# A change to a kernel

A Trainium2 kernel in raw Bass. Each change is traced through the code before it is run; then its result is given, and at the end why.

## The inputs

From the reference program:

~~~python
D_MODEL = 1024
BATCH = 1
SEQ = 512
DEPTH = 1
ATT_HEADS = 8
ATT_KV_HEADS = 2
ATT_HEAD_DIM = 64
ATT_GROUP = ATT_HEADS // ATT_KV_HEADS
ATT_WIDTH = ATT_HEADS * ATT_HEAD_DIM
ATT_KV_WIDTH = ATT_KV_HEADS * ATT_HEAD_DIM
WINDOW = 128
ATT_BLOCK = 128
DN_HEADS = 4
DN_HEAD_DIM = 128
DN_WIDTH = DN_HEADS * DN_HEAD_DIM
CONV_WIDTH = 4
DN_CHUNK = 64
D_MIX = ATT_WIDTH + DN_WIDTH
IN_SPLITS = (ATT_WIDTH, ATT_KV_WIDTH, ATT_KV_WIDTH, 3 * DN_WIDTH, DN_HEADS, DN_HEADS, DN_WIDTH)
D_IN_PROJ = ATT_WIDTH + 2 * ATT_KV_WIDTH + 4 * DN_WIDTH + 2 * DN_HEADS
PEER_HEADS = 8
N_KEYS = 128
N_EXPERTS = N_KEYS * N_KEYS
PEER_QDIM = 128
PEER_HALF = PEER_QDIM // 2
PEER_TOPK = 16
PEER_TOKEN_BLOCK = 128
EPS = 1e-6
kernel_name = "hybrid_swa_sink_gdn_peer_block"
_drawn_inputs = setup_inputs
def setup_inputs(seed: int = 0) -> dict:
    key = jax.random.key(seed)
    ks = jax.random.split(key, 20)
    L = DEPTH
    nrm = jax.random.normal
    dt = jnp.exp(jax.random.uniform(ks[9], (L, DN_HEADS), minval=jnp.log(1e-3), maxval=jnp.log(1e-1)))
    return {
        "x": nrm(ks[0], (BATCH, SEQ, D_MODEL), jnp.float32),
        "norm_mix_g": 1.0 + 0.02 * nrm(ks[1], (L, D_MODEL), jnp.float32),
        "w_in": nrm(ks[2], (L, D_MODEL, D_IN_PROJ), jnp.float32) * D_MODEL ** -0.5,
        "att_q_norm_g": 1.0 + 0.02 * nrm(ks[3], (L, ATT_HEAD_DIM), jnp.float32),
        "att_k_norm_g": 1.0 + 0.02 * nrm(ks[4], (L, ATT_HEAD_DIM), jnp.float32),
        "att_sinks": nrm(ks[5], (L, ATT_HEADS), jnp.float32),
        "att_out_norm_g": 1.0 + 0.02 * nrm(ks[6], (L, ATT_WIDTH), jnp.float32),
        "dn_conv_w": nrm(ks[7], (L, CONV_WIDTH, 3 * DN_WIDTH), jnp.float32) * CONV_WIDTH ** -0.5,
        "dn_a_log": jnp.log(jax.random.uniform(ks[8], (L, DN_HEADS), minval=1.0, maxval=16.0)),
        "dn_dt_bias": dt + jnp.log(-jnp.expm1(-dt)),
        "dn_out_norm_g": 1.0 + 0.02 * nrm(ks[10], (L, DN_HEAD_DIM), jnp.float32),
        "w_out": nrm(ks[11], (L, D_MIX, D_MODEL), jnp.float32) * D_MIX ** -0.5,
        "norm_ffn_g": 1.0 + 0.02 * nrm(ks[12], (L, D_MODEL), jnp.float32),
        "peer_w_q": nrm(ks[13], (L, D_MODEL, PEER_HEADS * PEER_QDIM), jnp.float32) * D_MODEL ** -0.5,
        "peer_sub_keys": nrm(ks[14], (L, PEER_HEADS, 2, N_KEYS, PEER_HALF), jnp.float32) * PEER_HALF ** -0.5,
        "peer_u": nrm(ks[15], (L, N_EXPERTS, D_MODEL), jnp.float32) * D_MODEL ** -0.5,
        "peer_v": nrm(ks[16], (L, N_EXPERTS, D_MODEL), jnp.float32) * D_MODEL ** -0.5,
    }
def setup_inputs(seed=0):
    import zlib
    import numpy as np
    out = dict(_drawn_inputs(seed))
    spreads = {}
    factors = {'att_q_norm_g': 4.441,
     'att_k_norm_g': 5.587,
     'att_sinks': 3.416,
     'att_out_norm_g': 4.938,
     'dn_out_norm_g': 7.314,
     'norm_ffn_g': 8.0,
     'peer_w_q': 4.865,
     'peer_sub_keys': 4.872,
     'peer_u': 5.362,
     'peer_v': 4.868}
    for name, (base, spread) in spreads.items():
        noise = np.random.default_rng([zlib.crc32(name.encode()), seed]).standard_normal(out[name].shape)
        drawn = base * np.exp(spread * noise) if base else spread * noise
        out[name] = jnp.asarray(drawn.astype(out[name].dtype))
    for name, factor in factors.items():
        out[name] = (out[name] * factor).astype(out[name].dtype)
    return out
~~~

## The kernel

This version passes the check below. Parts that the changes do not touch are left out, as marked.

~~~python
from contextlib import ExitStack
import concourse.bass as bass
from concourse import mybir
P = 128
T = 512
TB = T // P
D = 1024
KD = D // P
EPS = 1e-6
HD = 64
NH = 8
NKV = 2
# ... lines 13 to 26 left out
PH = 8
NK = 128
HALF = 64
TOPK = 16
HA = PH * TOPK
PAIRS = [(0, 1, 16), (1, 1, 8), (2, 1, 5), (3, 1, 4), (4, 1, 3), (5, 3, 2), (8, 8, 1)]
# ... lines 33 to 43 stand in the diff
F32R = mybir.dt.float32r
U32 = mybir.dt.uint32
ALU = mybir.AluOpType
# ... lines 47 to 49 left out
    def link(ins):
        count[0] += 1
        ins.then_inc(sem, 1)
        eng.wait_ge(sem, count[0])
    return link
class Banks:
    def __init__(self, banks, done, taken):
        self.banks, self.done, self.taken = banks, done, taken
        self.names, self.consumer = [], []
    def add(self, name, consumer):
        self.names.append(name)
        self.consumer.append(consumer)
    def n(self, name):
        return self.names.index(name)
    def bank(self, name):
        return self.banks[self.n(name) % len(self.banks)]
# ... lines 66 to 78 left out
class Memory:
    def __init__(self, nc):
        self.nc, self.live = nc, {}
    def take(self, name, shape, dt=F32, at_end=False):
        size = 4
        for n in shape[1:]:
            size *= n
        size = -(-size // 64) * 64
        at = -(-self.nc.sbuf_base // 64) * 64
        gaps = []
        for a, b in sorted(self.live.values()) + [(self.nc.sbuf_usable_end // 64 * 64, 0)]:
            if a - at >= size:
                gaps.append((at, a - size))
            at = max(at, b)
        assert gaps, (name, size, self.live)
        at = gaps[-1][1] if at_end else gaps[0][0]
        self.live[name] = (at, at + size)
        return self.nc.alloc_sbuf_tensor_at(name, shape, dt, offset=at)
    def over(self, name, shape, under, dt=F32, at=0):
        return self.nc.alloc_sbuf_tensor_at(name, shape, dt, offset=self.live[under][0] + at)
# ... lines 99 to 105 left out
        def sb(name, shape, dt=F32):
            t = self.take(name, shape, dt)
            ctx.callback(self.drop, name)
            return t
        return sb
def build_masks(nc, m, pool, made):
    link = chain(pool, made, [0])
    link(nc.gpsimd.memset(m.ident[:], 0.0))
    link(nc.gpsimd.affine_select(out=m.ident[:], in_=m.ident[:], compare_op=ALU.not_equal, fill=1.0,
                                 base=0, pattern=[[-1, P]], channel_multiplier=1))
# ... lines 116 to 140 left out
        link(nc.gpsimd.affine_select(out=v, in_=v, compare_op=ALU.is_ge, fill=0.0, base=0,
                                     pattern=[[-s, P // s], [0, s]], channel_multiplier=1))
        link(nc.gpsimd.affine_select(out=v, in_=v, compare_op=ALU.is_ge, fill=0.0, base=s - 1,
                                     pattern=[[s, P // s], [0, s]], channel_multiplier=-1))
# ... lines 145 to 147 left out
def input_projection(nc, m, ps, sem, x, norm_mix_g, w_in, conv_w, a_log, dt_bias, q_norm_g, k_norm_g):
# ... lines 149 to 169 left out
    banks = Banks(ps, done, {"act": sem("proj_by_act"), "dve": sem("proj_by_dve")})
    first = [("xT", 0), ("xT", 1), ("tokens", 0), ("xT", 2), ("tokens", 1), ("xT", 3), ("tokens", 2), ("tokens", 3)]
    for what, b in first:
        if what == "xT":
# ... lines 174 to 199 left out
    with ExitStack() as ctx:
        sb = m.mem.local(ctx)
# ... lines 202 to 226 left out
        with nc.Block() as block:
            @block.sync
            def _(sp):
# ... lines 230 to 235 left out
                for b in range(TB):
                    sp.dma_start(xs[:, b, :], xv[b]).then_inc(x_in[b], 16)
                    if b == 0:
                        sp.dma_start(gain[:], norm_mix_g[0:1, :].broadcast_to([P, D])).then_inc(g_in, 16)
# ... lines 240 to 243 left out
                sp.dma_start(alog[:], a_log[0:1, :].broadcast_to([P, DN])).then_inc(small_in, 16)
                sp.dma_start(dtb[:], dt_bias[0:1, :].broadcast_to([P, DN])).then_inc(small_in, 16)
                sp.dma_start(qg[:], q_norm_g[0:1, :].broadcast_to([P, HD])).then_inc(small_in, 16)
                sp.dma_start(kg[:], k_norm_g[0:1, :].broadcast_to([P, HD])).then_inc(small_in, 16)
# ... lines 248 to 250 left out
            def _(pool):
# ... lines 252 to 264 left out
                link(nc.gpsimd.tensor_tensor(ssd[:], ssd[:], m.neg_half[:, 0:1].unsqueeze(2)
                                             .broadcast_to([P, 2 * DN, TB]), ALU.pow))
# ... lines 267 to 270 left out
                nc.gpsimd.tensor_tensor(ssa[:], ssa[:], m.neg_half[:, 0:1].unsqueeze(2)
                                        .broadcast_to([P, TB, NH + NKV]), ALU.pow).then_inc(att_pow, 1)
            @block.scalar
            def _(act):
# ... lines 275 to 372 left out
            def _(dve):
# ... lines 374 to 476 left out
            def _(pe):
# ... lines 478 to 549 left out
def prepare_mixers(nc, m, ps, sem, sinks, att_out_g, w_att_in, w_out):
# ... lines 551 to 560 left out
    banks = Banks(ps[0:5], done, {"act": sem("prep_by_act"), "dve": sem("prep_by_dve")})
# ... lines 562 to 584 left out
    with ExitStack() as ctx:
        sb = m.mem.local(ctx)
# ... lines 587 to 606 left out
        with nc.Block() as block:
            @block.sync
            def _(sp):
                sp.dma_start(snk[:], sinks[0:1, :].broadcast_to([P, NH])).then_inc(small_in, 16)
                sp.dma_start(ag[:], att_out_g[0:1, :].broadcast_to([P, ATT])).then_inc(small_in, 16)
# ... lines 612 to 617 left out
            def _(pe):
# ... lines 619 to 736 left out
            def _(act):
# ... lines 738 to 787 left out
            def _(pool):
# ... lines 789 to 818 left out
            def _(dve):
# ... lines 820 to 915 left out
def recurrence(nc, m, ps, sem, wa_in, w_out_in, w_q_in, w_out, w_q, dn_out_g, x):
# ... lines 917 to 920 left out
    banks = Banks(ps[4:8], filled, {"dve": sem("fill_by_dve")})
# ... lines 922 to 934 left out
    with ExitStack() as ctx:
        sb = m.mem.local(ctx)
# ... lines 937 to 950 left out
        with nc.Block() as block:
            @block.sync
            def _(sp):
                sp.dma_start(dg[:], dn_out_g[0:1, :].broadcast_to([P, DH])).then_inc(dg_in, 16)
# ... lines 955 to 963 left out
            def _(pe):
# ... lines 965 to 1014 left out
            def _(dve):
                link = chain(dve, vlink, [0])
                def z_gain(b):
                    link(nc.vector.tensor_tensor(r4(m.z[:, b, :]), r4(m.z[:, b, :]),
                                                 dg[:].unsqueeze(1).broadcast_to([P, DN, DH]), ALU.mult))
# ... lines 1020 to 1022 left out
                def o_norm(b):
                    dve.wait_ge(o_pow, b + 1)
                    link(nc.vector.tensor_tensor(r4(ot[:, b, :]), r4(ot[:, b, :]),
                                                 oss[:, b, :].unsqueeze(2).broadcast_to([P, DN, DH]), ALU.mult))
# ... lines 1027 to 1080 left out
            def _(pool):
                link = chain(pool, plink, [0])
                for b in range(TB):
                    pool.wait_ge(o_ss, b + 1)
                    link(nc.gpsimd.tensor_scalar(oss[:, b, :], oss[:, b, :], 1.0 / DH, EPS, ALU.mult, ALU.add))
                    nc.gpsimd.tensor_tensor(oss[:, b, :], oss[:, b, :], m.neg_half[:, 0:1].broadcast_to([P, DN]),
                                            ALU.pow).then_inc(o_pow, 1)
            @block.scalar
            def _(act):
# ... lines 1090 to 1107 left out
class Selection:
    PARTS = 13
    def __init__(self, nc, sem, mem, scores, sgate, sidx):
# ... lines 1111 to 1116 left out
        self.iota = mem.take("rt_iota_row", [P, NK])
        def part_of(name, shape, dt=F32):
            t = mem.over(name, shape, "selection", dt, 4 * at[0])
# ... lines 1120 to 1124 left out
        self.top = part_of("top", [P, 2, PH, TOPK])
        self.idx = part_of("top_index", [P, 2, PH, TOPK], U32)
        self.idxf = part_of("top_index_f", [P, 2, PH, TOPK])
        self.step = part_of("index_steps", [P, 2, PH, TOPK])
        self.cand = part_of("sums", [P, PH, NPAIR])
        self.best = part_of("best", [P, PH, TOPK])
        self.pos = part_of("best_place", [P, PH, TOPK], U32)
        self.posf = part_of("best_place_f", [P, PH, TOPK])
        self.packed = part_of("packed", [P, HA])
        self.words = part_of("packed_words", [P, HA], U32)
        self.words2 = part_of("packed_low", [P, HA], U32)
        self.column = part_of("pair_column", [P, HA])
        self.small = part_of("rt_small", [P, 3, HA])
        self.zsum = part_of("rt_z", [P, PH])
        self.row0 = part_of("row_starts", [P, TOPK])
        self.rowd = part_of("row_lengths", [P, TOPK])
        assert at[0] <= 3 * D
        self.wide = mem.over("selectors", [P, HA, TOPK], "mix", F32, 4 * D)
    def link(self, dve):
        return chain(dve, self.links, self.linked)
    def rows(self, off, r, w):
        return self.cand[:, :, off:off + r * w].rearrange("p h (r w) -> p h r w", w=w)
    def first(self, a, r, w):
        return self.top[:, 0, :, a:a + r].unsqueeze(3).broadcast_to([P, PH, r, w])
    def second(self, r, w):
        return self.top[:, 1, :, 0:w].unsqueeze(2).broadcast_to([P, PH, r, w])
    def bc(self, ap, n):
        return ap.broadcast_to([P, PH, n])
    def flat(self, t):
        return t[:].rearrange("p h a -> p (h a)")
    def constants(self, pool):
        self.nc.gpsimd.iota(self.iota[:], pattern=[[1, NK]], base=0, channel_multiplier=0,
                            allow_small_or_imprecise_dtypes=True)
        at, before = 0, 0
        for a, r, w in PAIRS:
            for i in range(r):
                self.nc.gpsimd.memset(self.row0[:, a + i:a + i + 1], float(at))
                t = self.nc.gpsimd.memset(self.rowd[:, a + i:a + i + 1], float(at - before))
                at, before = at + w, at
        t.then_inc(self.consts, 1)
    def exps(self, act, b):
        act.wait_ge(self.subbed, b + 1)
        self.nc.scalar.activation(self.best[:], self.best[:], ACT.Exp).then_inc(self.exped, 1)
    def part(self, dve, b, part):
        nc, link = self.nc, self.link(dve)
        s1, s2 = self.scores[:, b, 0], self.scores[:, b, 1]
        if part == 0:
            for h in range(PH):
                nc.vector.max(self.top[:, 0, h, 0:8], s1[:, h, :])
            for h in range(PH):
                t = nc.vector.max(self.top[:, 1, h, 0:8], s2[:, h, :])
            link(t)
        elif part in (1, 2):
            q, s = part - 1, (s1, s2)[part - 1]
            for h in range(PH):
                nc.vector.max_index(self.idx[:, q, h, 0:8], self.top[:, q, h, 0:8], s[:, h, :])
            for h in range(PH):
# ... lines 1182 to 1184 left out
        elif part == 3:
            for q, s in ((0, s1), (1, s2)):
                for h in range(PH):
                    t = nc.vector.max(self.top[:, q, h, 8:16], s[:, h, :])
            link(t)
        elif part == 4:
            for q, s in ((0, s1), (1, s2)):
                for h in range(PH):
# ... lines 1193 to 1197 left out
        elif part == 5:
# ... lines 1199 to 1203 left out
            for h in range(PH):
                t = nc.vector.max(self.best[:, h, 0:8], self.cand[:, h, :])
            link(t)
            for h in range(PH):
                t = nc.vector.max_index(self.pos[:, h, 0:8], self.best[:, h, 0:8], self.cand[:, h, :])
            link(t)
            for h in range(PH):
# ... lines 1211 to 1213 left out
        elif part == 6:
            for h in range(PH):
                t = nc.vector.max(self.best[:, h, 8:16], self.cand[:, h, :])
            link(t)
            for h in range(PH):
                t = nc.vector.max_index(self.pos[:, h, 8:16], self.best[:, h, 8:16], self.cand[:, h, :])
            link(nc.vector.tensor_copy(self.zsum[:].unsqueeze(2), self.best[:, :, 0:1]))
            nc.vector.tensor_tensor(self.best[:], self.best[:], self.bc(self.zsum[:].unsqueeze(2), TOPK),
                                    ALU.subtract).then_inc(self.subbed, 1)
        elif part == 7:
            nc.vector.tensor_copy(self.posf[:], self.pos[:])
            link(nc.vector.tensor_copy(self.idxf[:], self.idx[:]))
            nc.vector.tensor_copy(self.step[:, :, :, 0:1], self.idxf[:, :, :, 0:1])
            link(nc.vector.tensor_tensor(self.step[:, :, :, 1:], self.idxf[:, :, :, 1:], self.idxf[:, :, :, :TOPK - 1],
                                         ALU.subtract))
            nc.vector.scalar_tensor_tensor(self.step[:, 0], self.step[:, 0], 64.0,
                                           self.rowd[:].unsqueeze(1).broadcast_to([P, PH, TOPK]),
                                           ALU.mult, ALU.add)
# ... lines 1232 to 1241 stand in the diff
            nc.vector.tensor_scalar(self.words2[:], self.words[:], 63, None, ALU.bitwise_and)
            link(nc.vector.tensor_scalar(self.words[:], self.words[:], 6, None, ALU.logical_shift_right))
            nc.vector.tensor_copy(self.small[:, 0, :], self.words[:])
            link(nc.vector.tensor_copy(self.column[:], self.words2[:]))
            link(nc.vector.tensor_tensor(self.column[:], self.flat(self.posf), self.column[:], ALU.subtract))
        elif part == 10:
            link(nc.vector.tensor_tensor(self.wide[:], self.column[:].unsqueeze(2).broadcast_to([P, HA, TOPK]),
                                         self.iota[:, 0:TOPK].unsqueeze(1).broadcast_to([P, HA, TOPK]),
                                         ALU.is_ge))
        elif part == 12:
            nc.vector.tensor_reduce(self.small[:, 2, :], self.wide[:], AX, ALU.add)
# ... lines 1253 to 1255 left out
            out = (self.small[:, 1, :] if b else self.sgate).rearrange("p (h a) -> p h a", h=PH)
            t = nc.vector.tensor_tensor(out, self.best[:], self.bc(self.zsum[:].unsqueeze(2), TOPK), ALU.mult)
            if b:
                t.then_inc(self.pairs_ready, 1)
            else:
                link(nc.vector.scalar_tensor_tensor(self.column[:], self.small[:, 0, :], float(NK), self.small[:, 2, :],
                                                    ALU.mult, ALU.add))
                link(nc.vector.tensor_copy(self.sidx, self.column[:]))
def output_projection(nc, m, ps, sem, w_out_in, w_q_in, early_u_in, u_t, norm_ffn_g, w_q, keys, h_dram, sel):
# ... lines 1265 to 1268 left out
    banks = Banks(ps, done, {"act": sem("out_by_act"), "dve": sem("out_by_dve")})
# ... lines 1270 to 1276 left out
    for g in plan:
        if g[0] == "xT":
            for half in range(2):
                banks.add(g + (half,), "dve")
        elif g[0] == "s":
            for hh in range(2):
                for p in range(2):
                    banks.add(("s", g[1], p, hh), "dve" if p else "act")
        else:
            banks.add(g, ("act", "dve")[g[2] % 2] if g[0] == "q" else "dve")
    def k4(ap):
        return ap.rearrange("p (k t) -> p k t", k=4)
    def part(t, b, half):
        return t[:, 4 * half:4 * half + 4, b * P:(b + 1) * P]
    with ExitStack() as ctx:
        sb = m.mem.local(ctx)
# ... lines 1293 to 1298 left out
        kt = m.mem.over("sub_keys", [P, PH, NK], "ffn_gain")
        raw = [m.w_raw[0][:, KO:], m.w_raw[1][:, KO:], m.w_raw[0][:, 0:KO], m.w_raw[1][:, 0:KO]]
        qT = m.mem.over("qT", [P, PH, T], "mixT_split")
        xn = m.mix
        with nc.Block() as block:
            @block.sync
            def _(sp):
                sp.dma_start(gain[:], norm_ffn_g[0:1, :].broadcast_to([P, D])).then_inc(g_in, 16)
# ... lines 1307 to 1310 left out
                for i in range(2):
                    sp.dma_start(m.u_raw[i], u_t[NK - EARLY + i]).then_inc(early_u_in[i], 16)
                sp.wait_ge(normed, TB)
                sp.dma_start(kt[:], keys.rearrange("p (h n) -> p h n", h=PH)).then_inc(k_in, 16)
# ... lines 1315 to 1318 left out
            def _(pe):
# ... lines 1320 to 1353 left out
                def key_scores(b):
# ... lines 1355 to 1357 left out
                    for hh in range(2):
                        for p in range(2):
                            banks.wait_free(pe, ("s", b, p, hh))
                        for h in range(4):
                            for p in range(2):
                                v = slice(p * HALF, (p + 1) * HALF)
                                t = nc.tensor.matmul(banks.bank(("s", b, p, hh))[:, h * NK:(h + 1) * NK],
# ... lines 1365 to 1382 left out
            def _(act):
# ... lines 1384 to 1395 left out
                def x_high(b):
                    for half in range(2):
                        banks.wait_full(act, ("xT", b, half))
                        nc.scalar.activation(part(m.xh, b, half), k4(banks.bank(("xT", b, half))[:]),
                                             ACT.Copy).then_inc(x_hi, 1)
                def query_out(th, j):
                    g = ("q", th, j)
                    banks.wait_full(act, g)
                    nc.scalar.activation(qT[:, 2 * j:2 * j + 2, th * TH:(th + 1) * TH],
                                         banks.bank(g)[:].rearrange("p (e t) -> p e t", e=2),
                                         ACT.Copy).then_inc(banks.taken["act"], 1)
# ... lines 1407 to 1430 left out
                split_w(5)
                query_out(0, 0)
# ... lines 1433 to 1443 stand in the diff
                link = chain(pool, plink, [0])
                for b in range(TB):
# ... lines 1446 to 1450 left out
            def _(dve):
# ... lines 1452 to 1464 left out
                def x_low(b):
                    for half in range(2):
                        dve.wait_ge(x_hi, 2 * b + half + 1)
                        nc.vector.tensor_tensor(part(m.xl, b, half), k4(banks.bank(("xT", b, half))[:]),
                                                part(m.xh, b, half).bitcast(F32),
                                                ALU.subtract).then_inc(banks.taken["dve"], 1)
                def query_out(th, j):
                    g = ("q", th, j)
                    banks.wait_full(dve, g)
                    nc.vector.tensor_copy(qT[:, 2 * j:2 * j + 2, th * TH:(th + 1) * TH],
                                          banks.bank(g)[:].rearrange("p (e t) -> p e t", e=2)
                                          ).then_inc(banks.taken["dve"], 1)
# ... lines 1477 to 1511 left out
                query_out(0, 1)
                query_out(0, 3)
                scores_out(0)
                scores_out(1)
# ... lines 1516 to 1527 stand in the diff
    def __init__(self, nc, sem, slots, xn0, sidx, sgate, table, take):
        self.nc, self.slots, self.xn0, self.sidx, self.sgate, self.table = nc, slots, xn0, sidx, sgate, table
        self.landed = [sem(f"pair_rows{i}") for i in range(len(slots))]
        self.dots, self.gelus, self.coefs, self.summed = (sem(n) for n in (
# ... lines 1532 to 1536 left out
    def slot(self, k):
        return self.slots[k % len(self.slots)]
    def cols(self, g):
        return slice(GRP4 * (g % 2), GRP4 * (g % 2) + GRP4)
    def fetch(self, pool, k):
        n = len(self.slots)
# ... lines 1543 to 1546 left out
    def dot(self, dve, k):
        n = len(self.slots)
# ... lines 1549 to 1552 left out
    def gelu(self, act, g):
        act.wait_ge(self.dots, GRP4 * (g + 1))
        self.nc.scalar.activation(self.g[:, self.cols(g)], self.s[:, self.cols(g)], ACT.Gelu).then_inc(self.gelus, 1)
    def add(self, dve, k):
        g, at = k // GRP4, k % (2 * GRP4)
        if k % GRP4 == 0:
            dve.wait_ge(self.gelus, g + 1)
            self.nc.vector.tensor_tensor(self.c[:, self.cols(g)], self.g[:, self.cols(g)],
                                         self.sgate[:, GRP4 * g:GRP4 * (g + 1)], ALU.mult).then_inc(self.coefs, 1)
            dve.wait_ge(self.coefs, g + 1)
        if k >= 2:
            dve.wait_ge(self.summed, k - 1)
        total = self.sums[:, k % 2, :]
        self.nc.vector.scalar_tensor_tensor(total, self.slot(k)[:, D:], self.c[:, at:at + 1], total,
                                            ALU.mult, ALU.add).then_inc(self.summed, 1)
    def vector_steps(self, dve, steps):
        for what, k in steps:
            (self.dot if what == "dot" else self.add)(dve, k)
    def scalar_steps(self, act, steps):
        for what, k in steps:
            if what == "dot" and k % GRP4 == GRP4 - 1:
                self.gelu(act, k // GRP4)
def pair_steps(rates):
    todo = [(what, GRP4 * g + i) for g in range(HA // GRP4) for what in ("dot", "add") for i in range(GRP4)]
    places, at, due = [], 0, 0.0
    for rate in rates:
        due += rate
        here = []
        while at < len(todo) and due >= 1.0:
            what, k = todo[at]
            if what == "add" and k % GRP4 == 0 and ("dot", k + GRP4 - 1) in here:
                break
            here.append(todo[at])
            at, due = at + 1, due - 1.0
        places.append(here)
    places[-1] = places[-1] + todo[at:]
    return places
def routing(nc, m, ps, sem, u_in, next_u, u_t, v_rows, gates, gelus, pairs_of_0, steps, sel, nxt):
# ... lines 1591 to 1594 left out
    banks = Banks(ps, done, {"act": sem("rt_by_act"), "dve": sem("rt_by_dve")})
# ... lines 1596 to 1600 left out
    NB_ = len(BATCHES)
    LAST = 4
    FIRST = EARLY - NB_ - LAST
# ... lines 1604 to 1620 stand in the diff
        banks.add(("up", n), "act")
        if n == SMALL_1:
            banks.add(("small", 1), "dve")
    for n, (b, k) in enumerate(BATCHES):
        banks.add(("up", early(n)), "act")
# ... lines 1626 to 1629 left out
    for n in range(EARLY - LAST, EARLY):
        banks.add(("up", n), "act")
    with ExitStack() as ctx:
        sb = m.mem.local(ctx)
        stage = sb("gate_stage", [P, 2, NK // GJ, ST, GJ])
        oj = m.mem.over("onehot_j", [P, RING, BT, NK], "onehots")
        oi = m.mem.over("onehot_i", [P, RING, BT, NK], "onehots", F32, 4 * RING * BT * NK)
        og = sb("onehot_gated", [P, RING, BT, NK])
        smallT = sb("rt_smallT", [P, 2, 3, P])
        small, iota = sel.small, sel.iota
        u_raw = m.u_raw
        uh, ul = m.u_split[:, 0:2, :], m.u_split[:, 2:4, :]
        ge = m.early_gelu
# ... lines 1643 to 1649 left out
        with nc.Block() as block:
            @block.sync
            def _(sp):
                def load_u(n):
                    if n >= NU:
                        sp.wait_ge(u_lo, n - NU + 1)
                    if n < EARLY:
                        sp.dma_start(u_raw[n % NU], u_t[NK - EARLY + n]).then_inc(u_in[n % NU], 16)
                    else:
                        sp.dma_start(u_raw[n % NU], u_t[n - EARLY]).then_inc(next_u[n % NU], 16)
                for n in range(2, FIRST + NU):
                    load_u(n)
                for n, (b, k) in enumerate(BATCHES):
# ... lines 1663 to 1669 left out
                    if n == 2 * NBT:
                        banks.wait_full(sp, ("small", TB - 1))
                        for i in range(len(m.v_raw)):
                            sp.dma_start(m.v_raw[i], v_rows[i]).then_inc(nxt.v_in[i], 16)
                for half in range(2):
                    sp.wait_ge(stored[half], 16 * (TD // ST // 2))
                sp.dma_start(m.gates_0, gates[0]).then_inc(nxt.g_in[0], 16)
                for n in range(EARLY - LAST + NU, EARLY + NU):
                    load_u(n)
            @block.gpsimd
            def _(pool):
                for n in range(1, FIRST):
                    pool.wait_ge(u_hi, n + 1)
                    if n == 1:
# ... lines 1684 to 1690 stand in the diff
                def up(n):
                    g = ("up", n)
                    banks.wait_free(pe, g)
                    pe.wait_ge(u_lo, n + 1)
                    q = n % 2
                    for k in range(KD):
                        w = slice(k * P, (k + 1) * P)
                        nc.tensor.matmul(banks.bank(g)[:, 0:TD], uh[:, q, w], m.xh[:, k, P:], start=(k == 0), stop=False)
                        nc.tensor.matmul(banks.bank(g)[:, 0:TD], uh[:, q, w], m.xl[:, k, P:], start=False, stop=False)
                        t = nc.tensor.matmul(banks.bank(g)[:, 0:TD], ul[:, q, w], m.xh[:, k, P:], start=False,
                                             stop=(k == KD - 1))
                    t.then_inc(done, 1)
                def pairs(b):
                    banks.wait_free(pe, ("small", b))
                    pe.wait_ge(sel.pairs_ready, b)
# ... lines 1706 to 1709 left out
                for n in range(FIRST):
                    up(n)
                    if n == SMALL_1:
                        pairs(1)
                for n, (b, k) in enumerate(BATCHES):
                    up(early(n))
                    pe.wait_ge(oj_ready, n + 1)
                    for i in range(BT // 4):
# ... lines 1718 to 1720 left out
                        for q in range(4):
                            t = nc.tensor.matmul(banks.bank(g)[:, q * NK:(q + 1) * NK],
# ... lines 1723 to 1727 left out
                for n in range(EARLY - LAST, EARLY):
                    up(n)
            @block.scalar
            def _(act):
                def split_u(n):
                    if n < EARLY:
                        act.wait_ge(u_in[n % NU], 16 * (n // NU + 1))
                    else:
                        act.wait_ge(next_u[n % NU], 16)
                    if n >= 2:
                        banks.wait_full(act, ("up", n - 2))
                    nc.scalar.activation(uh[:, n % 2, :], u_raw[n % NU], ACT.Copy).then_inc(
# ... lines 1740 to 1752 stand in the diff
                    wait_products(act, n)
                    for t in range(BT):
                        ins = nc.scalar.activation(og[:, slot(b, k), t, :], oi[:, slot(b, k), t, :], ACT.Copy,
# ... lines 1756 to 1770 left out
                                             banks.bank(g)[:].rearrange("p (t g j) -> p t g j", t=4, j=GJ),
                                             ACT.Copy).then_inc(banks.taken["act"], 1)
                split_u(0)
# ... lines 1774 to 1781 stand in the diff
                        pairs_of_0.scalar_steps(act, steps[n - 2 * NBT - 1])
                    if n:
                        evict(n - 1)
                    for b in sub_at:
                        if n == sub_at[b] + 2:
                            sel.exps(act, b)
                evict(NB_ - 1)
                pairs_of_0.scalar_steps(act, steps[NBT - 1])
                for n in range(EARLY - LAST, EARLY):
                    gelu(n)
            @block.vector
            def _(dve):
# ... lines 1794 to 1800 left out
                def one_hot(out, n, q):
                    b, k = BATCHES[n]
                    return nc.vector.tensor_tensor(
                        out[:, slot(b, k)], iota[:].unsqueeze(1).broadcast_to([P, BT, NK]),
                        smallT[:, b % 2, q, k * BT:(k + 1) * BT].unsqueeze(2).broadcast_to([P, BT, NK]), ALU.is_equal)
                def early_low(n):
                    if n < EARLY:
                        dve.wait_ge(u_hi, n + 1)
                        u_low(nc.vector, n).then_inc(u_lo, 1)
                    else:
                        dve.wait_ge(nxt.u_hi_ready, n - EARLY + 1)
                        u_low(nc.vector, n).then_inc(nxt.u_ready, 1)
# ... lines 1813 to 1815 left out
                    one_hot(oi, n, 0).then_inc(oi_ready, 1)
                early_low(0)
                sel.link(dve)(nc.vector.memset(pairs_of_0.sums[:], 0.0))
# ... lines 1819 to 1824 stand in the diff
                for n in range(NB_):
                    if n + 1 < NB_:
# ... lines 1827 to 1830 left out
                    if n in beside:
                        sel.part(dve, *beside[n])
                    for c in small_after(n - 1):
# ... lines 1834 to 1840 stand in the diff
    BODY = GJ
    NM = (NK - EARLY) // BODY
    NT = NK // BODY
    NMT = NM * BODY
    LAG = 2
    h_in, g_in, v_in = sem("h_again"), nxt.g_in, nxt.v_in
    ge_in = [sem(f"gelu_in{i}") for i in range(NG2)]
    u_hi_ready, u_ready, v_hi_ready, v_ready = nxt.u_hi_ready, nxt.u_ready, sem("v_hi_ready"), sem("v_ready")
# ... lines 1849 to 1852 left out
    n_before = sum(what == "dot" for place in before for what, _ in place)
    f = lambda ap: ap.bitcast(F32)
    with ExitStack() as ctx:
        sb = m.mem.local(ctx)
# ... lines 1857 to 1859 left out
        h = m.mem.over("h_rows", [P, TB, D], "u_split")
        vh2 = sb("v_hi", [P, 2, D], F32R)
        vl2 = sb("v_lo", [P, 2, D], F32R)
        vh_late = m.mem.over("v_hi_late", [P, 2, D], "u_raw", F32R)
        vl_late = m.mem.over("v_lo_late", [P, 2, D], "u_raw_more", F32R)
# ... lines 1865 to 1869 left out
        def vl(n):
            return halves(vl2, vl_late, n)
# ... lines 1872 to 1878 stand in the diff
            @block.sync
            def _(sp):
# ... lines 1881 to 1888 left out
                def load_u(n):
                    sp.wait_ge(u_ready, n - NU + 1)
                    sp.dma_start(u_raw[n % NU], u_t[n]).then_inc(u_in[n % NU], 16)
# ... lines 1892 to 1898 stand in the diff
                load_gates(1)
                for n in range(NK):
                    if n + NU + 2 < NMT:
                        load_u(n + NU + 2)
                    if NMT <= n + NG2 < NK:
                        load_gelu(n + NG2)
                    if n and n - 1 + NV < NK:
# ... lines 1906 to 1915 left out
                    sp.wait_ge(rows_out, o + 2)
                    sp.dma_start(out[0, b * P:(b + 1) * P, c], h[:, b, c]).then_inc(out_done, 16)
# ... lines 1918 to 1924 stand in the diff
                def up(it, jj):
                    n = it * BODY + jj
                    pe.wait_ge(u_ready, n + 1)
                    if not (isinstance(it, int) and it == 0 and jj < 2):
                        pe.wait_ge(gelu_done, n - 1)
                    q, bank = jj % 2, bank_up[jj % 2][:, 0:TD]
# ... lines 1931 to 1948 left out
                def body(it):
                    for jj in range(BODY):
                        up(it, jj)
# ... lines 1952 to 1956 left out
                for n in range(NMT - LAG, NK):
                    down(n, n, last=(n == NK - 1))
            @block.scalar
            def _(act):
                def split_u(n):
                    act.wait_ge(u_in[n % NU], 16 * (n // NU + 1))
                    if n >= 2:
                        act.wait_ge(up_done, n - 1)
                    nc.scalar.activation(uh[:, n % 2, :], u_raw[n % NU], ACT.Copy).then_inc(u_hi_ready, 1)
                def split_v(n):
                    act.wait_ge(v_in[n % NV], 16 * (n // NV + 1))
                    if NMT <= n < NMT + 2:
                        act.wait_ge(u_ready, NMT)
# ... lines 1970 to 1972 left out
                def split_act(n):
                    act.wait_ge(gate_f, n + 1)
# ... lines 1975 to 1980 stand in the diff
                        pairs_of_0.scalar_steps(act, steps[n - 1])
                    if n < NMT:
                        act.wait_ge(up_done, n + 1)
                        if n >= NG2:
                            act.wait_ge(gate_f, n - NG2 + 1)
                        nc.scalar.activation(ge[n % NG2][:], bank_up[n % 2][:, 0:TD], ACT.Gelu).then_inc(gelu_done, 1)
                    if n + 2 < NMT:
                        split_u(n + 2)
# ... lines 1989 to 1991 left out
            def _(dve):
                def split_u(n):
                    dve.wait_ge(u_hi_ready, n + 1)
                    nc.vector.tensor_tensor(ul[:, n % 2, :], u_raw[n % NU], f(uh[:, n % 2, :]),
                                            ALU.subtract).then_inc(u_ready, 1)
# ... lines 1997 to 2000 left out
                def gate(n):
                    if n < NMT:
                        dve.wait_ge(gelu_done, n + 1)
                    else:
                        dve.wait_ge(ge_in[n % NG2], 16 * ((n - NMT) // NG2 + 1))
                    it, jj = n // BODY, n % BODY
                    if jj == 0:
                        dve.wait_ge(g_in[it % 2], 16 * (it // 2 + 1))
# ... lines 2009 to 2019 stand in the diff
                    if n < NK:
                        gate(n)
                    if n + 2 < NMT:
                        split_u(n + 2)
                    if n:
                        split_v(n - 1)
                    if n < NK:
                        pairs_of_0.vector_steps(dve, steps[n])
                total = pairs_of_0.sums
                dve.wait_ge(pairs_of_0.summed, HA)
# ... lines 2030 to 2032 left out
                dve.wait_ge(pairs_of_0.summed, HA + 1)
                nc.vector.tensor_tensor(h[:, 0, :], h[:, 0, :], total[:, 0, :], ALU.add).then_inc(rows_out, 1)
                for o in range(6):
                    dve.wait_ge(down_done, NK + o)
                    v_ = h[:, 1 + o // 2, o % 2 * T:(o % 2 + 1) * T]
                    nc.vector.tensor_tensor(v_, v_, bank_down[o][:], ALU.add).then_inc(rows_out, 1)
def hybrid_layer(nc, a, out):
    gates = nc.dram_tensor("gates", [NK // GJ, NK, TD, GJ], F32, kind="Internal").ap()
    gelus = nc.dram_tensor("early_gelus", [EARLY, P, TD], F32, kind="Internal").ap()
    h_dram = nc.dram_tensor("h_spill", [P, TB, D], F32, kind="Internal").ap()
    with ExitStack() as ctx:
        sem = lambda name: ctx.enter_context(nc.semaphore(name))
        ps = [ctx.enter_context(nc.psum_tensor(f"bank{i}", [P, 512], F32)) for i in range(8)]
        mem = Memory(nc)
        m = Tensors()
        m.mem = mem
# ... lines 2049 to 2076 left out
        m.s = mem.take("scores", [P, TB, 2, PH, NK], at_end=True)
# ... lines 2078 to 2093 left out
        sgate, sidx = mem.take("pair_gate", [P, HA]), mem.take("pair_index", [P, HA], U32)
        sel = Selection(nc, sem, mem, m.s, sgate[:], sidx[:])
        output_projection(nc, m, ps, sem, w_out_in, w_q_in, early_u_in, a["peer_u"], a["norm_ffn_g"], a["peer_w_q"],
                          a["peer_sub_keys"], h_dram, sel)
        mem.keep("mix", 4 * D + 4 * HA * TOPK)
        mem.drop("mix", "acc")
        u_more = mem.take("u_raw_more", [P, NU - 2, D])
        m.u_raw += [u_more[:, i, :] for i in range(NU - 2)]
        rows = m.s[:].rearrange("p b q h n -> p (b q h n)").rearrange("p (i d) -> p i d", i=4)
# ... lines 2103 to 2120 stand in the diff
def kernel(**inputs):
    import numpy as np
# ... lines 2123 to 2126 left out
    a["peer_sub_keys"] = a["peer_sub_keys"][0].transpose(1, 3, 0, 2).reshape(P, PH * NK)
    a["peer_uv"] = np.concatenate([a["peer_u"][0], a["peer_v"][0]], axis=1)
    a["peer_u"] = a["peer_u"][0].reshape(NK, NK, KD, P).transpose(1, 3, 2, 0).reshape(NK, P, D)
# ... lines 2130 to 2140 left out
~~~

## The check

Each version is built for the chip and then run in the instruction-level simulator with its race detector on. The run must end, and the outputs must be finite and agree with the reference within bounds. A version can fail by a data race, a semaphore race, a deadlock, NaN or inf, wrong values, a read of memory that it has not written, or a refusal by the build. The simulator fills memory that was never written with NaN and refuses most reads of bytes that still belong to an earlier tile. The race detector takes semaphore waits and drains, with what follows from them, as order. Queue order serves between TensorE's matmuls and transposes, except in the row-tile case below; on another engine it does not order a compute instruction's write after an earlier compute instruction's read, whatever the distance. It also counts as data races, when nothing orders them, two engines on one PSUM bank and 32-partition quadrant, reads included; two matmuls from different row tiles of one tiling mode into one bank and quadrant; and two Pool instructions in which different Q7 cores both read or both write the same 16 partitions, the cores being counted from each operand's start partition. A wait on an engine's compute instruction covers its earlier compute instructions. Most reads of SBUF or PSUM bytes last written under another tensor's name are refused, padding included.

## Change 1, to the kernel above

~~~diff
--- before.py
+++ after.py
@@ -33,11 +33,11 @@
 NPAIR = sum(r * w for _, r, w in PAIRS)
 GT = 4
 NG = NK // GT
-EARLY = 72
+EARLY = 80
 NU = 4
 TD = T - P
 GRP4 = 4
-AHEAD = 7
+AHEAD = 5
 GJ = 2 * GT
 BIG = 3.0e38
 F32 = mybir.dt.float32
@@ -1232,10 +1232,11 @@
             link(nc.vector.tensor_tensor(self.wide[:], self.flat(self.posf).unsqueeze(2).broadcast_to([P, HA, TOPK]),
                                          self.row0[:].unsqueeze(1).broadcast_to([P, HA, TOPK]), ALU.is_ge))
         elif part in (8, 11):
-            v = self.wide[:].rearrange("p (h k) a -> p h k a", h=PH)
-            q = 0 if part == 8 else 1
-            link(nc.vector.tensor_tensor(v, v, self.step[:, q].unsqueeze(2).broadcast_to([P, PH, TOPK, TOPK]),
-                                         ALU.mult))
+            for h in range(PH):
+                v = self.wide[:, h * TOPK:(h + 1) * TOPK, :]
+                t = nc.vector.tensor_tensor(v, v, self.step[:, 0 if part == 8 else 1, h].unsqueeze(1)
+                                            .broadcast_to([P, TOPK, TOPK]), ALU.mult)
+            link(t)
         elif part == 9:
             link(nc.vector.tensor_reduce(self.packed[:], self.wide[:], AX, ALU.add))
             link(nc.vector.tensor_copy(self.words[:], self.packed[:]))
@@ -1433,11 +1434,10 @@
                 query_out(0, 2)
                 scores_out(0)
                 scores_out(1)
-                query_out(1, 0)
-                query_out(1, 2)
+                for j in range(4):
+                    query_out(1, j)
                 scores_out(2)
                 scores_out(3)
-                sel.exps(act, 0)
             @block.gpsimd
             def _(pool):
                 sel.constants(pool)
@@ -1516,12 +1516,8 @@
                 dve.wait_ge(sel.consts, 1)
                 banks.wait_taken(dve, ("s", 0, 0, 1))
                 banks.wait_taken(dve, ("s", 0, 1, 1))
-                for step in range(4):
+                for step in range(AHEAD):
                     sel.part(dve, 0, step)
-                query_out(1, 1)
-                for step in range(4, AHEAD):
-                    sel.part(dve, 0, step)
-                query_out(1, 3)
                 scores_out(2)
                 scores_out(3)
 class Gathered:
@@ -1604,17 +1600,18 @@
     def early(n):
         return FIRST + n
     todo = [(0, part) for part in range(AHEAD, sel.PARTS)] + [(b, part) for b in range(1, TB) for part in range(sel.PARTS)]
-    in_first = todo[:sel.PARTS - AHEAD + sel.PARTS + 8]
-    left = todo[len(in_first):]
+    in_first = todo[:sel.PARTS - AHEAD + sel.PARTS]
+    behind_1 = todo[len(in_first):][:7]
+    left = todo[len(in_first) + len(behind_1):]
     beside = {}
     for i, what in enumerate(left):
-        beside[i * 29 // len(left)] = what
+        beside[i * 30 // len(left)] = what
     assert len(beside) == len(left)
     ready_at = {what[0]: n for n, what in beside.items() if what[1] == sel.PARTS - 1}
-    sub_at = {b: 0 for b in range(2, TB)}
+    sub_at = {2: 0}
     sub_at.update((what[0], n) for n, what in beside.items() if what[1] == 6)
     turned_at = {b: n + 1 for b, n in ready_at.items()}
-    SMALL_1, EXPS_1 = 14, 12
+    SMALL_1, EXPS = 21, {5: 0, 16: 1}
     def small_after(n):
         return [b for b, at in turned_at.items() if at == n]
     for n in range(FIRST):
@@ -1684,7 +1681,7 @@
                         pool.wait_ge(u_lo, 1)
                     u_low(nc.gpsimd, n).then_inc(u_lo, 1)
                 pool.wait_ge(sel.scores_read, 1)
-                for k in range(sum(what == "dot" for place in steps for what, _ in place)):
+                for k in range(nxt.fetched):
                     pairs_of_0.fetch(pool, k)
             @block.tensor
             def _(pe):
@@ -1740,13 +1737,14 @@
                         u_hi if n < EARLY else nxt.u_hi_ready, 1)
                 def gelu(n):
                     banks.wait_full(act, ("up", n))
-                    if n:
-                        act.wait_ge(nxt.ge_out, 16 * n)
-                    nc.scalar.activation(ge[:], banks.bank(("up", n))[:, 0:TD],
+                    if n >= 2:
+                        act.wait_ge(nxt.ge_out[n % 2], 16 * (n // 2))
+                    nc.scalar.activation(ge[:, n % 2, :], banks.bank(("up", n))[:, 0:TD],
                                          ACT.Gelu).then_inc(banks.taken["act"], 1)
-                    split_u(n + 2)
+                    if n + 1 < EARLY:
+                        split_u(n + 2)
                     banks.wait_taken(act, ("up", n))
-                    act.dma_start(gelus[n], ge[:]).then_inc(nxt.ge_out, 16)
+                    act.dma_start(gelus[n], ge[:, n % 2, :]).then_inc(nxt.ge_out[n % 2], 16)
                 def gated(n):
                     b, k = BATCHES[n]
                     act.wait_ge(oi_ready, n + 1)
@@ -1774,8 +1772,8 @@
                 split_u(1)
                 for n in range(FIRST):
                     gelu(n)
-                    if n == EXPS_1:
-                        sel.exps(act, 1)
+                    if n in EXPS:
+                        sel.exps(act, EXPS[n])
                 for n in range(NB_):
                     gated(n)
                     if n > 2 * NBT:
@@ -1819,6 +1817,8 @@
                 for b, part in in_first:
                     sel.part(dve, b, part)
                 pairs_out(1)
+                for b, part in behind_1:
+                    sel.part(dve, b, part)
                 dve.wait_ge(u_lo, FIRST)
                 early_low(FIRST)
                 first_keys(0)
@@ -1834,7 +1834,7 @@
                         pairs_out(c)
                     if n >= 2 * NBT:
                         pairs_of_0.vector_steps(dve, steps[n - 2 * NBT])
-                for n in range(EARLY - LAST + 1, EARLY + 2):
+                for n in range(EARLY - LAST + 1, EARLY + 1):
                     early_low(n)
 def experts(nc, m, ps, sem, u_in, u_t, v_rows, gates, gelus, h_dram, out, pairs_of_0, before, steps, nxt):
     NV, NG2, NA = 4, 4, 4
@@ -1872,7 +1872,8 @@
         gt = m.gate_tiles
         af = m.mem.over("act_tile", [P, TD], "early_gelu")
         ge = [m.mem.over(f"gelu_tile{i}", [P, TD], "mix_kept", F32, 4 * (2 * D + TD * i)) for i in range(2)]
-        ge += [sb(f"gelu_tile{i}", [P, TD]) for i in range(2, NG2)]
+        ge.append(m.mem.over("gelu_tile2", [P, TD], "early_gelu", F32, 4 * TD))
+        ge += [sb(f"gelu_tile{i}", [P, TD]) for i in range(3, NG2)]
         ah = sb("act_hi", [P, NA, TD], F32R)
         al = sb("act_lo", [P, NA, TD], F32R)
         with nc.Block() as block:
@@ -1892,7 +1893,8 @@
                 def load_gelu(n):
                     sp.wait_ge(gate_f, n - NG2 + 1)
                     if n == NMT:
-                        sp.wait_ge(nxt.ge_out, 16 * EARLY)
+                        for i in range(2):
+                            sp.wait_ge(nxt.ge_out[i], 16 * (EARLY // 2))
                     sp.dma_start(ge[n % NG2][:], gelus[n - NMT]).then_inc(ge_in[n % NG2], 16)
                 load_u(NU)
                 load_u(NU + 1)
@@ -1918,7 +1920,7 @@
                 sp.wait_ge(out_done, 16 * 7)
             @block.gpsimd
             def _(pool):
-                for k in range(n_before, HA):
+                for k in range(nxt.fetched, HA):
                     pairs_of_0.fetch(pool, k)
             @block.tensor
             def _(pe):
@@ -1975,6 +1977,7 @@
                     if n >= NA:
                         act.wait_ge(down_done, n - NA + 1)
                     nc.scalar.activation(ah[:, n % NA, :], af[:], ACT.Copy).then_inc(gate_hi, 1)
+                split_u(1)
                 for n in range(NK + 1):
                     if n:
                         split_act(n - 1)
@@ -2009,11 +2012,13 @@
                     if n:
                         dve.wait_ge(gated, n)
                     else:
-                        dve.wait_ge(nxt.ge_out, 16 * EARLY)
+                        for i in range(2):
+                            dve.wait_ge(nxt.ge_out[i], 16 * (EARLY // 2))
                     nc.vector.tensor_tensor(af[:], ge[n % NG2][:], gt[:, it % 2, :, jj], ALU.mult).then_inc(gate_f, 1)
                 def split_act(n):
                     dve.wait_ge(gate_hi, n + 1)
                     nc.vector.tensor_tensor(al[:, n % NA, :], af[:], f(ah[:, n % NA, :]), ALU.subtract).then_inc(gated, 1)
+                split_u(1)
                 for n in range(NK + 1):
                     if n:
                         split_act(n - 1)
@@ -2103,18 +2108,19 @@
         more = mem.take("pair_rows", [P, 2, 2 * D])
         slots = [rows[:, i] for i in range(4)] + [more[:, i] for i in range(2)]
         pairs_of_0 = Gathered(nc, sem, slots, m.mix[:, 0, :], sidx[:], sgate[:], a["peer_uv"], mem.take)
-        rates = [2.0] * (P // 8) + [2.7] * (NK - EARLY) + [1.0] * EARLY
+        rates = [2.0] * (P // 8) + [3.0] * (NK - EARLY) + [1.0] * EARLY
         steps = pair_steps(rates)
         before, after = steps[:P // 8], steps[P // 8:]
         m.u_split = mem.take("u_split", [P, 2 * 2, D], F32R)
-        m.early_gelu = mem.take("early_gelu", [P, TD])
+        m.early_gelu = mem.take("early_gelu", [P, 2, TD])
         m.v_raw = [mem.over(f"v_raw{i}", [P, D], "selection", F32, 4 * D * i)[:] for i in range(3)]
         m.v_raw.append(mem.over("v_raw3", [P, D], "mix_kept", F32, 4 * D)[:])
         onehots = mem.take("onehots", [P, 2, TD, GJ])
         m.gate_tiles, m.gates_0 = onehots, onehots[:, 0]
         nxt = Tensors()
         nxt.g_in, nxt.v_in = [sem(f"gates_in{i}") for i in range(2)], [sem(f"v_in{i}") for i in range(4)]
-        nxt.u_hi_ready, nxt.u_ready, nxt.ge_out = sem("u_hi_ready"), sem("u_ready"), sem("early_gelu_out")
+        nxt.u_hi_ready, nxt.u_ready, nxt.ge_out = sem("u_hi_ready"), sem("u_ready"), [sem(f"early_gelu_out{i}") for i in range(2)]
+        nxt.fetched = sum(what == "add" for place in before for what, _ in place) + len(slots)
         v_rows = a["peer_v"][0].rearrange("(i j) d -> j i d", j=NK)
         routing(nc, m, ps, sem, early_u_in, u_in, a["peer_u"], v_rows, gates, gelus, pairs_of_0, before, sel, nxt)
         experts(nc, m, ps, sem, u_in, a["peer_u"], v_rows, gates, gelus, h_dram, out, pairs_of_0, before, after, nxt)
~~~

### Trace

1. Hunks in order.
- Constants: `EARLY` 72→80, `AHEAD` 7→5.
- Parts 8/11: one multiply into `wide` becomes eight per-head multiplies.
- Output projection, act: `query_out(1, j)` for j=0..3 instead of j=0 and 2; `sel.exps(act, 0)` goes.
- Output projection, dve: `query_out(1, 1)` and `query_out(1, 3)` go; parts 0..4 run.
- Routing schedule: `in_first`, `behind_1`, `left`, `sub_at`, `SMALL_1`, `EXPS`.
- Pool fetch count becomes `nxt.fetched`, in routing and experts.
- `gelu`: two halves of `early_gelu`, two semaphores `ge_out[0..1]`; the last `split_u` is dropped.
- Act calls `sel.exps` at n=5 and 16; dve runs `behind_1`; the dve tail stops at `EARLY`.
- Experts: `gelu_tile2` over `early_gelu`; `load_gelu` and `gate` wait on two semaphores; `split_u(1)` on act and dve.
- Layer: rates 2.7→3.0, `early_gelu` [P,2,TD], `fetched`.

2. Parts 8/11. `wide` is [P, 128, 16]; head h takes rows 16h..16h+15, times `step[:, q, h]` [P,16] spread over 16 rows. The old form repeated `step[:, q]` over k in the same way. The slices are disjoint, and `link(t)` on the eighth covers the earlier seven. All operands are fp32 in SBUF starting at partition 0. Same values, ordered.

3. Query evacuation. Who is the registered consumer of each `("q", 1, j)`? The unchanged line is `banks.add(g, ("act", "dve")[g[2] % 2] if g[0] == "q" else "dve")`. With g = ("q", 1, j), g[2] is j: j=0 and 2 are "act", j=1 and 3 are "dve". The hunk moves the odd ones to act, where `query_out` ends `.then_inc(banks.taken["act"], 1)`. No hunk touches the registration. So the bookkeeping still expects dve increments for (1,1) and (1,3), but none come from those groups.

4. Counts. Let A and D be the act and dve totals through scores 0 and 1. Before: act reaches A+1, A+2 with (1,0), (1,2); dve reaches D+1, D+2 with (1,1), (1,3). After: act reaches A+1..A+4 with (1,0)..(1,3); dve stays at D until it runs `scores_out(2)`, whose p=1 banks are registered "dve". So D+1 and D+2 can now be given only by scores of block 2.

5. Who waits for D+1 or D+2? Key scores of block 2 read `qT` columns 256 to 383 on PE, since half th=1 is `th * TH:(th + 1) * TH`, with TH left out but two halves filling T=512. Those columns, for heads 2j and 2j+1 with j=1 and 3, were formerly written by dve, and `query_out` on dve has a single increment, `banks.taken["dve"]`. PE must therefore have waited on that semaphore to see the write; a cross-engine read needs a semaphore. The exact wait in `key_scores` (lines 1355-1357) is left out, as is the body of `wait_taken`. The only signal the passing version gives for the write of (1,3) is dve count D+2, or something that follows from it.

6. Follow it. PE before block 2's matmuls waits for dve ≥ D+2. Dve, after its five parts, goes straight to `scores_out(2)`, which must wait for the banks of ("s", 2, 1, hh) to be full. Those are filled only by PE's block 2 matmuls. PE waits for dve, dve waits for PE: a cycle. Act, past its four query copies, also sits in `scores_out(2)`. Could another dve take supply the two counts? Parts 0..4 increment `sel` links, not `taken`; `x_low` takes precede all queries. Nothing else does.

7. Could the queries be stuck or passed earlier? Act's `banks.wait_full(act, g)` concerns `done`, counted by group in order, so all four copies proceed. The act-side wait for (1,2) asks A+2 and is now met by (1,1), before (1,2) is copied; that alone would be a hazard on `qT`, but the dve wait holds PE first.

8. Could bank reuse rescue it? If block 3's scores reuse the query banks eight groups on, `wait_free` would also ask for dve counts, met only by block 2 takes. That lies behind the cycle. The plan's order is left out.

9. `exps` move. Part 6 of block 0 is now in routing's `in_first` (todo starts at part 5). Act at n=5 waits `subbed` ≥ 1, dve issues it needing from act only `split_u(0)`, which comes before the loop. Block 1's at n=16 waits 2; `in_first` runs through (1,12), and (0,12) is after `exps(0)`. `behind_1` holds (2,0..6), `sub_at[2]=0`, so exps at n=2; (2,12) is left index 5, at n=5*30//19=7. For block 3, part 6 is index 12, n=18, exps at 20; part 12 is index 18, n=28. Order is consistent.

10. `ge_out`. gelu(n) for n≥2 waits 16*(n//2) on parity n%2: n=2 asks 16, n=3 asks 16, n=79 asks 624, exactly the prior stores of that half. Each semaphore has at most one store in flight at a wait. Finals: 16*40=640 each.

11. Split pipeline. gelu(78) runs split_u(80), the first next tile; gelu(79) runs none. Dve tail ends at early_low(80). Experts' `split_u(1)` on act then gives `u_hi_ready` 2 and dve gives `u_ready` 2. Counts match; 80 % NU is 0, so slots agree.

12. `gelu_tile2` lies on half 1 of `early_gelu`. Act writes it at n=2 after `split_act(1)`, which waits `gate_f` ≥ 2, and gate(0) waited both `ge_out` at 640. That closes.

13. Weighing. The certain mismatch is act taking groups registered to dve; dve's count lacks two before block 2's scores, and a PE wait for dve's query copies cannot be met. Were the hidden wait weaker, a `qT` race would follow instead. Forecast: PE, dve and act stall in the output projection, a deadlock.

Verdict before the run: it deadlocks (chance of passing: 4 in 100).

### Result

The version deadlocked.

~~~text
DeadlockException: Deadlock detected!
simulate(): machine quiescent with 13 timeline(s) still parked — deadlock:
  Core 0: DVE waits for PE, PE waits for DVE.
  The program has branches, so an instruction said to be still to come may never run.
  Core 0: DVE is stuck at I-4718 (TensorCopy, kernel.py:1481): out_done (Sem195) is 36 and must be >= 38. PE I-4392 (Matmult, kernel.py:1365) would add 1, but comes 8 instructions after I-4384, where PE is stuck; 7 more instructions would add to it.
  Core 0: PE is stuck at I-4384 (EventSemaphore, just before kernel.py:1365): out_by_dve (Sem208) is 26 and must be >= 28. DVE I-4718 (TensorCopy, kerne
~~~

## Trying a fix

Steps 3 to 6 found it. PE I-4384 waits for out_by_dve 28, which stays at 26: act copies (1,1) and (1,3), registered to dve. DVE I-4718 needs out_done 38 against 36. The message is cut. The registration must name act for half 1, matching the moved copies.

~~~diff
--- before.py
+++ after.py
@@ -1285,5 +1285,5 @@
                     banks.add(("s", g[1], p, hh), "dve" if p else "act")
         else:
-            banks.add(g, ("act", "dve")[g[2] % 2] if g[0] == "q" else "dve")
+            banks.add(g, "act" if g[0] == "q" and (g[1] == 1 or g[2] % 2 == 0) else "dve")
     def k4(ap):
         return ap.rearrange("p (k t) -> p k t", k=4)
~~~

With all four half-1 groups registered to act, the wait for (1,3) likely becomes act's fourth query increment, which needs nothing from block 2, and dve's next two counts belong to its block 2 scores. Act's copy order 0 to 3 likely matches the plan, whose order is left out. Half 0 keeps its consumers. The main risk is a hidden fault in the routing schedule, the doubled `early_gelu` or the overlaid `gelu_tile2`, although their printed counts close. Chance of passing: 82 in 100.

The patched version passed the check.

The pass confirms that booking all four half-1 groups to act breaks the cycle of waits, and that the hunks behind the stall pass in this combination; none was tested alone, and the patched version was not run on a chip. The patch cures the fault: it adds no wait and gives up no part of the change. The plan's order and the wait on (1,3) were guessed at left-out lines. The try's "act's fourth query increment" holds only when counted within half 1: act also copies (0,0) and (0,2) before, so it is act's sixth query increment in all. No printed line shows another place to mend.

## Why change 1 failed

A wait can be met only by increments that are still reachable, and the booking of a bank decides which engine's count its waits ask for. The rule comes from the code and the message. Before the change the vector queue copied the odd groups itself, ahead of `scores_out(2)`, so booking and copies agreed. A chip would hang too (not run): the engines synchronise only through semaphores, as the page "Trainium Architecture — The Big Picture" of the Trainium skill states.

The trace in hindsight. The forecast was right. Steps 3 to 6 decided it. Step 7's "met by (1,1), before (1,2) is copied" is sound under the old booking, and the repair removes it. Steps 5 and 6 rested on the left-out wait in `key_scores` and the left-out body of `wait_taken`; the result bears them out, since PE is stuck on the dve count just before that matmul. The hidden order in step 8 was not needed. Steps 9 to 12 concern lines that mostly lie after the stall in this version; the patched version passes with those lines as they are.

To carry over. When a bank's evacuation moves to another engine, check that the table naming its consumer moves too, and count each engine's increments against every wait derived from that table.
